# A change to a kernel

A Trainium2 kernel in raw Bass. Each change is traced through the code before it is run; then its result is given, and at the end why.

## The inputs

From the reference program:

~~~python
D_MODEL = 1024
BATCH = 1
SEQ = 256
DEPTH = 2
N_MEM = 256
RMS_EPS = 1e-6
MAX_POS_OFFSET = 1024
MASK_VALUE = -1e30
SSM_GROUPS = 32
SSM_GROUP_CH = 16
SSM_WIDTH = SSM_GROUPS * SSM_GROUP_CH
SSM_STATE = 64
MLA_HEADS = 8
MLA_Q_RANK = 512
MLA_KV_RANK = 256
MLA_NOPE = 64
MLA_ROPE = 32
MLA_V = 64
MLA_WIDTH = MLA_HEADS * MLA_V
ROPE_THETA = 10000.0
Q_BLOCK = 128
HG_HEADS = 4
HG_DK = 128
HG_DV = 128
HG_WIDTH = HG_HEADS * HG_DK
HG_CHUNK = 64
X_HEADS = 4
X_HEAD_DIM = 128
X_WIDTH = X_HEADS * X_HEAD_DIM
D_FF = -(-(8 * D_MODEL) // (3 * 256)) * 256
N_BRANCH = 3
IN_SPLITS = [SSM_WIDTH, MLA_Q_RANK, MLA_KV_RANK, MLA_ROPE,
             HG_HEADS * HG_DK, HG_HEADS * HG_DK, HG_HEADS * HG_DV, HG_HEADS * HG_DV,
             N_BRANCH * D_MODEL]
D_IN = sum(IN_SPLITS)
HEAD_DIM = 64
A_HEADS = 8
A_KV = 1
A_WINDOW = 128
A_QBLOCK = 128
B_HEADS = 8
B_KV = 2
CMP_LEN = 32
CMP_STRIDE = 16
CMP_HIDDEN = 256
SLC_LEN = 64
SLC_TOPN = 8
WIN_LEN = 512
B_QBLOCK = 128
C_HEADS = 16
def setup_inputs(seed=0):
    out = dict(first_inputs(seed))
    for name, value in second_inputs(seed + 1).items():
        if name != "x":
            out[name + "_2"] = value
    return out
def setup_inputs(seed=0):
    import zlib
    import numpy as np
    out = dict(_drawn_inputs(seed))
    spreads = {}
    factors = {'ssm_lam_re': 64.0,
     'ssm_lam_im': 3.712,
     'ssm_b_re': 5.275,
     'ssm_b_im': 5.169,
     'ssm_c_re': 5.256,
     'ssm_c_im': 5.194,
     'ssm_log_step': 3.943,
     'mla_q_norm': 8.0,
     'mla_kv_norm': 4.61,
     'norm_cross': 7.441,
     'norm_mem': 4.862,
     'b_ada_2': 8.0,
     'norm_g_2': 8.0,
     'a_sinks_2': 22.211,
     'cmp_pe_k_2': 8.0,
     'cmp_w1_k_2': 5.437,
     'cmp_w2_k_2': 5.116,
     'cmp_pe_v_2': 8.0,
     'final_g_2': 7.38}
    for name, (base, spread) in spreads.items():
        noise = np.random.default_rng([zlib.crc32(name.encode()), seed]).standard_normal(out[name].shape)
        drawn = base * np.exp(spread * noise) if base else spread * noise
        out[name] = __import__('jax').numpy.asarray(drawn.astype(out[name].dtype))
    for name, factor in factors.items():
        out[name] = (out[name] * factor).astype(out[name].dtype)
    return out
~~~

## The kernel

This version passes the check below. Parts that the changes do not touch are left out, as marked.

~~~python
from contextlib import ExitStack
import itertools
import math
import numpy as np
import concourse.bass as bass
from concourse import mybir
F32 = mybir.dt.float32
I32 = mybir.dt.int32
U8 = mybir.dt.uint8
ALU = mybir.AluOpType
ACT = mybir.ActivationFunctionType
AXX = mybir.AxisListType.X
P = 128
S = 256
TT = S // P
# ... lines 16 to 36 left out
QK = NOPE + ROPE
# ... lines 38 to 46 left out
CMP_N, CMP_L, CMP_S, CMP_H = 15, 32, 16, 256
# ... lines 48 to 51 left out
def shape_constants():
# ... lines 53 to 55 left out
    parts["ident"] = np.eye(P)
# ... lines 57 to 74 left out
    last = (np.arange(CMP_N) * CMP_S + CMP_L - 1)[None, None, :]
    parts["cmpmask"] = np.where(tok >= last, 0.0, NEG).reshape(P, -1)
# ... lines 77 to 79 left out
    at, cols, n = {}, [], 0
    for name, a in parts.items():
        at[name] = (n, n + a.shape[1])
# ... lines 83 to 90 left out
_, CONST_AT, _ = shape_constants()
NCONST = max(b for _, b in CONST_AT.values())
ROWS = {}
for _name, _n in (("mix", 8), ("cross", 8), ("mem", 8), ("ffn", 8), ("qn", 4), ("kvn", 2), ("gn", 1),
                  ("d", 4), ("lre", 16), ("lim", 16), ("lb0", 4), ("lb1", 4), ("c", 8), ("b_ada", 24)):
    ROWS[_name] = (sum(n for _, n in ROWS.values()), _n)
NROWS = sum(n for _, n in ROWS.values())
class Jobs:
    def __init__(self, names, work_done, work_free, bank, first=0):
        self.at = {n: first + i for i, n in enumerate(names)}
        assert len(self.at) == len(names)
# ... lines 102 to 105 left out
    def begin(self, pe, name, early=False):
# ... lines 107 to 109 left out
        else:
            while self.next in self.begun:
                self.next += 1
            assert n == self.next, (name, n, self.next)
# ... lines 114 to 117 left out
    def full(self, eng, name):
        n = self.at[name]
        eng.wait_ge(self.done, n + 1)
        return self.bank(n % len(self.free))
# ... lines 122 to 126 left out
class Ring:
    def __init__(self, pieces, landed, done, ring):
        self.pieces, self.landed, self.done, self.ring = pieces, landed, done, ring
        self.at = {p[0]: i for i, p in enumerate(pieces)}
        assert len(self.at) == len(pieces)
    def start(self, eng, n):
        _, src, kt, cols, _, _ = self.pieces[n]
# ... lines 134 to 142 left out
    def load(self, sp, before, first, summed):
        for n, (key, *_) in enumerate(self.pieces):
# ... lines 145 to 154 left out
    def arrived(self, eng, key):
# ... lines 156 to 158 left out
        _, _, kt, cols, _, _ = self.pieces[n]
# ... lines 160 to 165 left out
class Signals(dict):
    def __init__(self, stage, new):
        self.stage, self.new = stage, new
    def __missing__(self, name):
        self[name] = self.new(f"{name} {self.stage}".replace(" ", "_"))
# ... lines 171 to 178 left out
class Attention:
    def __init__(self, units, jobs, ojobs, sems, probs, turned, stats, ident, base=0):
        self.u, self.jobs, self.ojobs = units, jobs, ojobs
        self.negmax_ready, self.rows_ready = sems
        self.probs, self.turned, self.stats, self.ident = probs, turned, stats, ident
        self.steps = len(units) + LAG + 1
        self.base = base
    def stat(self, i, kind):
        c = 8 * (i % 4) + 2 * kind
        return self.stats[:, c:c + 2]
    def pe(self, nc, pe, i, between):
        if i < len(self.u):
            u = self.u[i]
            b = self.jobs.begin(pe, f"{u['name']} scores")
# ... lines 193 to 198 left out
        if 0 <= i - LAG < len(self.u):
            j = i - LAG
            u = self.u[j]
            b = self.jobs.begin(pe, f"{u['name']} turned")
            pe.wait_ge(self.rows_ready, self.base + j + 1)
            for t in range(TT):
                for s in range(-(-u["keys"][t] // P)):
                    n = min(P, u["keys"][t] - s * P)
                    ins = nc.tensor.transpose(b[0:n, s * S + t * P:s * S + (t + 1) * P],
                                              self.probs[:, j % PROBS, t, s * P:s * P + n], self.ident)
            ins.then_inc(self.jobs.done, 1)
        if 0 <= i - LAG - 1 < len(self.u):
            j = i - LAG - 1
            u = self.u[j]
            ojob, half, first, last = u["out"]
            if half == 0 and first:
                self.obank = self.ojobs.begin(pe, ojob)
            b = self.obank[:, half * S:half * S + S]
            self.jobs.evacuated(pe, f"{u['name']} turned")
# ... lines 218 to 220 left out
            for s, v in enumerate(vs):
                n = v.shape[0]
                t0 = P if s and u["keys"][0] <= P else 0
                ins = nc.tensor.matmul(b[:, t0:S], v, self.turned[0:n, j % 2, s, t0:S],
                                       start=first and s == 0, stop=last and s == len(vs) - 1)
            if half == u["halves"] - 1 and last:
                ins.then_inc(self.ojobs.done, 1)
    def act(self, nc, act, i):
        if 0 <= i - LAG < len(self.u):
            j = i - LAG
            u = self.u[j]
            b = self.jobs.full(act, f"{u['name']} turned")
            n = min(P, u["keys"][0])
            ins = nc.scalar.activation(self.turned[0:n, j % 2, 0, :], b[0:n, 0:S], ACT.Copy)
            if u["keys"][1] > P:
                t0 = P if u["keys"][0] <= P else 0
                ins = nc.scalar.activation(self.turned[:, j % 2, 1, t0:S], b[:, S + t0:2 * S], ACT.Copy)
            self.jobs.release(ins, f"{u['name']} turned")
        if i < len(self.u):
            u = self.u[i]
            b = self.jobs.full(act, f"{u['name']} scores")
# ... lines 242 to 244 left out
            for t in range(TT):
                n = u["keys"][t]
                ins = nc.scalar.activation(self.probs[:, i % PROBS, t, 0:n], b[:, t * S:t * S + n], ACT.Exp,
                                           bias=self.stat(i, 1)[:, t:t + 1], scale=u["scale"],
                                           accum_out=self.stat(i, 2)[:, t:t + 1])
            self.jobs.release(ins, f"{u['name']} scores")
    def dve(self, nc, dve, link, i):
        if i < len(self.u):
            u = self.u[i]
            b = self.jobs.full(dve, f"{u['name']} scores")
# ... lines 255 to 270 left out
                ins = nc.vector.tensor_scalar(self.stat(i, 1), most, -u["scale"], None, ALU.mult)
            elif u.get("floor") is not None:
                link(ins)
                ins = nc.vector.tensor_scalar(self.stat(i, 1), most, u["floor"], None, ALU.min)
            ins.then_inc(self.negmax_ready, 1)
        if 0 <= i - 1 < len(self.u):
            u = self.u[i - 1]
            den, inv = self.stat(i - 1, 2), self.stat(i - 1, 0)
            self.jobs.evacuated(dve, f"{u['name']} scores")
            if u.get("sink") is not None:
                link(nc.vector.tensor_tensor(den, den, self.stat(i - 1, 3), ALU.add))
            elif u.get("floor") is not None:
                link(nc.vector.tensor_scalar(den, den, 0.5, None, ALU.max))
            link(nc.vector.reciprocal(inv, den))
            for t in range(TT):
                row = self.probs[:, (i - 1) % PROBS, t, 0:u["keys"][t]]
                if u.get("gate") is not None:
                    ins = nc.vector.tensor_scalar(row, row, inv[:, t:t + 1], u["gate"][:, t:t + 1], ALU.mult, ALU.mult)
                else:
                    ins = nc.vector.tensor_scalar(row, row, inv[:, t:t + 1], None, ALU.mult)
            ins.then_inc(self.rows_ready, 1)
        if 0 <= i - LAG - 1 < len(self.u):
            u = self.u[i - LAG - 1]
            ojob, half, first, last = u["out"]
            if half == u["halves"] - 1 and last:
                b = self.ojobs.full(dve, ojob)
                self.ojobs.release(u["store"](nc, b), ojob)
PAIR_LAG = 2
class PairAttention:
# ... lines 300 to 317 stand in the diff
            return [(self.psum[:, b[0]:b[0] + 2, :], slice(0, 2))]
        return [(self.psum[:, b[n]:b[n] + 1, :], slice(n, n + 1)) for n in range(2)]
# ... lines 320 to 329 stand in the diff
    def outputs(self, nc, pe, j):
        u = self.u[j]
        ojob, first, last = u["out"]
        if first:
            self.obank = self.ojobs.begin(pe, ojob)
        vs = u["v"]
        for s in range(len(vs)):
            self.jobs.evacuated(pe, f"{u['name']} turned {s}")
        if "v_wait" in u:
            u["v_wait"](pe)
        for s, v in enumerate(vs):
            n = v[0].shape[0]
            for h in range(2):
                ins = nc.tensor.matmul(self.obank[64 * h:64 * h + 64, s * P:S], v[h], self.column(j, s)[0:n, h, :],
                                       start=first and s == 0, stop=last and s == len(vs) - 1)
        if last:
            ins.then_inc(self.ojobs.done, 1)
    def scores(self, nc, pe, which):
        banks = {}
        for i in which:
            banks[i] = [self.jobs.begin(pe, f"{self.u[i]['name']} scores {n}") for n in range(2)]
            self.u[i]["wait"](pe)
        last = len(self.u[which[0]]["parts"]) - 1
        for at in range(last + 1):
            for group in [which] if at else [(i,) for i in which]:
                for t in range(TT):
                    for i, h in itertools.product(group, range(2)):
                        q, k = self.u[i]["parts"][at]
                        n = self.u[i]["keys"][t]
                        ins = nc.tensor.matmul(banks[i][h][:, t * S:t * S + n], q(h, t), k(h, n), start=at == t == 0,
                                               stop=at == last and t == TT - 1)
                        if at == last and t == TT - 1:
                            ins.then_inc(self.jobs.done, 1)
    def turn(self, nc, pe, j):
        u = self.u[j]
        for s in range(-(-u["keys"][1] // P)):
            b = self.jobs.begin(pe, f"{u['name']} turned {s}")
            if s == 0:
                pe.wait_ge(self.rows_ready, self.base + j + 1)
            n = min(P, u["keys"][1] - s * P)
            for h in range(2):
                for t in range(TT):
                    if u["keys"][t] > s * P:
                        at = h * S + t * P if s == 0 else h * P
                        ins = nc.tensor.transpose(b[0:n, at:at + P],
# ... lines 375 to 384 stand in the diff
            b = self.jobs.full(act, f"{u['name']} turned {s}")
            n = min(P, u["keys"][1] - s * P)
            width = 256 if s else 512
            ins = nc.scalar.activation(self.column(j, s)[0:n], b[0:n, 0:width].rearrange("p (h t) -> p h t", h=2),
                                       ACT.Copy)
            self.jobs.release(ins, f"{u['name']} turned {s}")
    def exponentials(self, nc, act, i):
        u = self.u[i]
        self.jobs.full(act, f"{u['name']} scores 1")
        act.wait_ge(self.negmax_ready, self.base + i + 1)
        for h in range(2):
            b = self.bank(u["name"], h)
            if u.get("sink") is not None:
                nc.scalar.activation(self.stat(i, 3)[:, h, :], self.stat(i, 1)[:, h, :], ACT.Exp, bias=u["sink"](h))
            for t in range(TT):
                n = u["keys"][t]
                ins = nc.scalar.activation(self.row(i, h, t, n), b[:, t * S:t * S + n], ACT.Exp,
                                           bias=self.stat(i, 1)[:, h, t:t + 1],
                                           accum_out=self.stat(i, 2)[:, h, t:t + 1])
            self.jobs.release(ins, f"{u['name']} scores {h}")
    def dve(self, nc, dve, link, v, between=None):
        for i in visit(v - 2, len(self.u)):
            self.stored(nc, dve, i)
        for i in visit(v, len(self.u)):
            self.maxima(nc, dve, link, i)
        if between:
            between()
        for i in visit(v, len(self.u)):
            self.rows_normed(nc, dve, link, i)
    def maxima(self, nc, dve, link, i):
        u = self.u[i]
        views = self.banks(u["name"])
        self.jobs.full(dve, f"{u['name']} scores 1")
# ... lines 418 to 441 left out
    def rows_normed(self, nc, dve, link, i):
        u = self.u[i]
        den, inv = self.stat(i, 2), self.stat(i, 0)
        for n in range(2):
            self.jobs.evacuated(dve, f"{u['name']} scores {n}")
# ... lines 447 to 460 left out
    def stored(self, nc, dve, j):
        u = self.u[j]
        ojob, first, last = u["out"]
        if last:
            b = self.ojobs.full(dve, ojob)
            self.ojobs.release(u["store"](nc, b), ojob)
# ... lines 467 to 469 left out
def visit(v, of):
    return [i for i in (2 * v, 2 * v + 1) if 0 <= i < of]
def visit_jobs(units, fill):
    names = []
    for v, filling in enumerate(fill):
        for i in visit(v - 1, len(units)):
            names += [f"{units[i]} turned {s}" for s in range(1 if units[i].endswith("cmp") else 2)]
        for i in visit(v, len(units)):
            names += [f"{units[i]} scores {n}" for n in range(2)]
        names += [x for x in filling if not x.startswith(("silu", "part", "more"))]
    return names
def tensor_helpers(nc, pe, jobs, ojobs, ring, m):
    ones, ident = m["const"]("ones"), m["const"]("ident")
# ... lines 483 to 491 left out
    def sum_squares_after(name, source, squares, before, summed, nth, outputs, between=None):
# ... lines 493 to 538 left out
    def ada(layer, n):
        b = jobs.begin(pe, f"ada{layer}{n}")
        w = [ring.arrived(pe, f"ada{layer}{n}.{h}") for h in range(2)]
        for h in range(2):
            for k in range(4):
                ins = nc.tensor.matmul(b[32 * k:32 * k + 32, :], m["c_wide"][:, 4 * h + k, :], w[h][:, k, :],
                                       start=h == 0, stop=h == 1)
        close(ins)
    def ada_turned(layer, n):
        b = ojobs.begin(pe, f"ada{layer}{n} turned")
        jobs.evacuated(pe, f"ada{layer}{n}")
        for i in range(4):
            ins = nc.tensor.transpose(b[:, i * P:(i + 1) * P], m["ada_rows"][(6 * layer + n) % ADA_SLOTS][:, i * P:(i + 1) * P],
                                      ident)
        ins.then_inc(ojobs.done, 1)
    return close, sum_squares, sum_squares_after, transposed, natural, sum_summed, ada, ada_turned
def ada_store(V, dve, link, m, ojobs, layer, n):
    name = f"ada{layer}{n} turned"
# ... lines 557 to 559 left out
    at = ROWS["b_ada"][0] + 4 * n
    link(V.tensor_tensor(m["ada"][:, 24 * layer + 4 * n:24 * layer + 4 * n + 4], m["ada_sum"],
# ... lines 562 to 578 left out
def attention_jobs(units, fill=None):
    names = []
    for i in range(len(units) + LAG + 1):
        if i < len(units):
            names.append(f"{units[i]} scores")
        names += (fill or {}).get(i, [])
        if 0 <= i - LAG < len(units):
            names.append(f"{units[i - LAG]} turned")
# ... lines 587 to 630 left out
def layer_plan(layer, before):
# ... lines 632 to 639 left out
    for step in SSM_STEPS:
        what, n = step.split() if " " in step else (step, "")
        if what == "bu":
            assert (before + len(names)) % WORK_BANKS in (0, 1, 2, 4), (layer, n, before + len(names))
# ... lines 644 to 651 left out
    for _, turned, scored, fill in MLA_VISITS:
        names += [f"{MLA_UNITS[i]} turned {s}" for i in turned for s in range(2)]
        names += [f"{MLA_UNITS[i]} scores {n}" for i in scored for n in range(2)] + fill
# ... lines 655 to 659 left out
    names += [f"ada{l}{n}" for l, n in ADA_GAP[layer]]
# ... lines 661 to 663 left out
def layer_o_plan(layer):
    names = ["square latents", "hg out 0", "hg out 1", "ssm out 0", "ssm out 1"] + [f"mla heads{c}" for c in range(4)]
    names += ["square xc", "mem heads0", "mem heads1", "square xf"]
    return names + [f"ada{l}{n} turned" for l, n in ADA_GAP[layer]]
def layer_pieces(a, layer):
    out = []
    def piece(key, w, k0, kt, c0, cols, last, of=layer):
        source = [w[of, k0 * P:(k0 + kt) * P, c0:c0 + cols].rearrange("(k p) n -> p k n", p=P)]
        out.append((key, source, kt, cols, last, 1))
    def wide(key, w, c0, cols, last, of=layer):
        for h in range(2):
            piece(f"{key}.{h}", w, 4 * h, 4, c0, cols, last, of)
# ... lines 676 to 715 left out
    for l, n in ADA_GAP[layer]:
        wide(f"ada{l}{n}", a["w_ada_2"], 512 * n, 512, f"ada{l}{n}", l)
# ... lines 718 to 726 left out
        at, n = ROWS[name]
# ... lines 728 to 753 left out
def first_block_layer(nc, block, layer, a, m, sems, books):
# ... lines 755 to 760 left out
    psum = m["psum"]
    jobs, ojobs, ring = books[layer]
    jobs_before = books[layer - 1][0] if layer else None
    const, ident, ones = m["const"], m["const"]("ident"), m["const"]("ones")
    xT, hT, memT, par, sm = m["xT"], m["hT"], m["memT"], m["par"][layer], m["small"]
    G, QKr, SCR = m["G"], m["QK"], m["SCR"]
# ... lines 767 to 777 left out
    def later_mem(k):
        return SCR[:, S * k:S * k + S] if k < 4 else SCR[:, 2048 + S * (k - 4):2048 + S * (k - 3)]
# ... lines 780 to 793 left out
    A0 = SCR[:, 0:1024].rearrange("p (h t) -> p h t", t=S)
    A1 = SCR[:, 1024:1536].rearrange("p (h t) -> p h t", t=P)
    near = SCR[:, 2560:3072].rearrange("p (h t n) -> p h t n", h=HG_H, t=TT)
    hv = SCR[:, 1536:2560].rearrange("p (t n) -> p t n", t=TT)
    Bm = [SCR[:, 2560 + 512 * i:3072 + 512 * i] for i in range(2)]
    Cm = [SCR[:, 3584 + 512 * i:4096 + 512 * i] for i in range(2)]
    rot = [SCR[:, 2560 + 1024 * i:3584 + 1024 * i].rearrange("p (j c t) -> p j c t", j=2, c=2) for i in range(2)]
    products = [[x.rearrange("p (j c t) -> p j c t", j=2, c=2) for x in xs] for xs in (
        [m["vx"][:, :, :].rearrange("p t n -> p (t n)"), m["vm"][:, :, :].rearrange("p t n -> p (t n)")],
        [SCR[:, 0:1024], SCR[:, 1024:2048]], [QKr[:, 2048:3072], QKr[:, 3072:4096]])]
    ql_sq = SCR[:, 3072:4096].rearrange("p (k n) -> p k n", n=S)
    kv_sq = m["vm"][:, 1, :].rearrange("p (k n) -> p k n", n=S)
    swapped = SCR[:, 2048:2560]
    sg = [SCR[:, 512 * i:512 * i + 512] for i in range(2)]
    tmp = [SCR[:, 1024 + 512 * i:1536 + 512 * i] for i in range(2)]
    probs, turned = m["probs"], m["turned"]
# ... lines 810 to 812 left out
    def col(name, i=0, n=1):
        at, _ = ROWS[name]
# ... lines 815 to 827 left out
    one, two, three, four = (SCR[:, 3072 + 256 * i:3328 + 256 * i] for i in range(4))
    whole = SCR[:, 0:1024].rearrange("p (g m n t) -> p g m n t", g=2, m=2, n=2)
    gained_square, nfinal = m["gained_square"], m["nfinal"]
    tails = [SCR[:, 1024:1408], SCR[:, 1408:1792], kv.rearrange("p k t -> p (k t)")[:, 0:384], SCR[:, 4608:4992]]
    gate_mixed = [x.rearrange("p (k n) -> p k n", n=P) for x in (
        QKr[:, 1536:2048], QKr[:, 3072:3584], QKr[:, 3584:4096], SCR[:, 2048:2560])]
# ... lines 834 to 837 left out
    early_one, early_two, early_four = (SCR[:, 4096:4352], SCR[:, 4352:4608],
# ... lines 839 to 843 left out
    def early_sums(eng, key):
        first = SCR[:, 3072:4096] if key == "hi" else vx[:, :, :].rearrange("p t n -> p (t n)")
# ... lines 846 to 853 left out
    def gate_sums(eng, u):
# ... lines 855 to 857 left out
        else:
            first, second = (SCR[:, 2560 + 1024 * i:3584 + 1024 * i].rearrange("p (k g n) -> p k g n", g=2, n=P)
# ... lines 860 to 863 left out
    cross_mixed = {"vx": [vm[:, 0, :], vm[:, 1, :], kv.rearrange("p k t -> p (k t)"), SCR[:, 2048:2560]],
# ... lines 865 to 881 left out
        at = down_half(half, g)
# ... lines 883 to 919 left out
    att_sems = (negmax_ready, rows_ready)
    mla = PairAttention(mla_units, jobs, ojobs, att_sems, psum, m["pair_scratch"], m["stats"], ident, base=layer * UNITS)
    mem = Attention(mem_units, jobs, ojobs, att_sems, probs, turned, m["stats"], ident,
                    base=layer * UNITS + len(mla_units))
    @block.tensor
    def _(pe):
        (close, sum_squares, sum_squares_after, transposed, natural, sum_summed, ada,
# ... lines 927 to 929 left out
        def params():
            b = jobs.begin(pe, "params")
            pe.wait_ge(sig["steps_spread"], 1)
            nc.tensor.transpose(b[:, 0:NROWS], rows[0:NROWS, :], ident[0:NROWS, 0:NROWS])
            close(nc.tensor.transpose(b[:, P:P + NPAIR], srows, ident[0:NPAIR, 0:NPAIR]))
        def next_params():
            b = jobs.begin(pe, "next params")
            if layer == 0:
                pe.wait_ge(next_sig["steps_spread"], 1)
                nc.tensor.transpose(b[:, 0:NROWS], rows[0:NROWS, :], ident[0:NROWS, 0:NROWS])
                close(nc.tensor.transpose(b[:, P:P + NPAIR], srows, ident[0:NPAIR, 0:NPAIR]))
            else:
                pe.wait_ge(next_sig["rows_in"], 16 * NPARAM2)
                close(nc.tensor.transpose(b[:, 0:NROWS2], m["rows2"][0:NROWS2, :], ident[0:NROWS2, 0:NROWS2]))
        def turned_in(name, src, which, times=1):
            for c in which:
# ... lines 946 to 948 left out
                for _, i, t in itertools.product(range(times), range(2), range(TT)):
                    k = 2 * c + i
                    ins = nc.tensor.transpose(b[:, i * S + t * P:i * S + (t + 1) * P],
                                              src[:, t, k * P:(k + 1) * P], ident)
# ... lines 953 to 987 left out
        for n, part in enumerate(("re", "im")):
            b = jobs.begin(pe, f"bT {part}")
            pe.wait_ge(sig["b_made"], n + 1)
            for i in range(4):
                ins = nc.tensor.transpose(b[:, i * P:(i + 1) * P], Bm[n][:, i * P:(i + 1) * P], ident)
            close(ins)
        for n, part in enumerate(("re", "im")):
            b = jobs.begin(pe, f"cT {part}")
            pe.wait_ge(sig["c_made"], n + 1)
            for i in range(4):
                ins = nc.tensor.transpose(b[:, i * P:(i + 1) * P], Cm[n][:, i * P:(i + 1) * P], ident)
# ... lines 999 to 1206 left out
        for outputs, turned, scored, names in MLA_VISITS:
            for i in outputs:
                mla.outputs(nc, pe, i)
            for i in turned:
                mla.turn(nc, pe, i)
            if scored:
                mla.scores(nc, pe, scored)
# ... lines 1214 to 1279 left out
        def adaption(i):
            if layer == i == 0:
                pe.wait_ge(sig["c_spread"], 1)
            ada(*ADA_GAP[layer][i])
# ... lines 1284 to 1320 left out
        for u in range(FF_STEPS + DOWN_STEPS):
            down = u >= FF_STEPS
            banks, left_of = {}, {job: len(made) for job, made in PRODUCTS.items()}
            for job, p in FIRST_DOWN_ORDER if u == FF_STEPS else ORDER:
# ... lines 1325 to 1335 left out
                for at, left, right, first, last in (down_operands if down else ff_operands)(u, p):
                    at += S * i
                    ins = nc.tensor.matmul(banks[job][:, at:at + P], left, right, start=first, stop=last)
# ... lines 1339 to 1344 left out
    def _(act):
# ... lines 1346 to 1353 left out
        def root(dst, name, columns, n, book=jobs):
            b = book.full(act, name)
            return approximate_root(nc, dst, b[:, columns], n, m["eps"])
# ... lines 1357 to 1521 left out
        for _, turned, scored, _ in MLA_VISITS:
            for i in turned:
                mla.copies(nc, act, i)
            for i in scored:
# ... lines 1526 to 1562 left out
        def ada_copy(l, n):
            copy(f"ada{l}{n}", m["ada_rows"][(6 * l + n) % ADA_SLOTS])
# ... lines 1565 to 1592 left out
    def _(pool):
# ... lines 1594 to 1613 left out
        nc.gpsimd.memset(SCR[:, 2560:3072], 0.0).then_inc(sig["attn_cleared"], 1)
    @block.vector
    def _(dve):
        link = Chain(dve, dve_step)
        V = nc.vector
        def refine(name, nth, parts, book=jobs, scratch=m["newton"], signal="root"):
            b = book.full(dve, name)
            dve.wait_ge(sig[signal], nth)
            for at, r, n in parts:
                ins = refine_root(V, link, b[:, at], r, scratch[:, 0:at.stop - at.start], n)
# ... lines 1624 to 1641 left out
        def norm_memory(place, of, signal):
            at, _ = ROWS["mem"]
# ... lines 1644 to 1954 left out
        def scan(p):
# ... lines 1956 to 1962 left out
            b = psum[:, bank:bank + 2, :].rearrange("p j (c t) -> p j c t", c=2)
# ... lines 1964 to 2014 left out
        def mix_gate_tokens(which, to=gate_mixed):
# ... lines 2016 to 2061 left out
        for _, turned, scored, _ in MLA_VISITS:
            for i in scored:
                mla.maxima(nc, dve, link, i)
            if scored:
                u = scored[0] // 2
# ... lines 2067 to 2071 left out
                for i in scored:
# ... lines 2073 to 2135 left out
        def residual(prefix, before=None):
# ... lines 2137 to 2332 left out
A_UNITS = [f"a{c}" for c in range(4)]
B_UNITS = [f"b{c} {branch}" for c in range(4) for branch in ("slc", "win", "cmp")]
AB_UNITS = A_UNITS + B_UNITS
C_UNITS = [f"c{c}" for c in range(8)]
AB_FILL = [["kvc", "ks", "vs"],
           ["qb0", "hidden v", "hidden k"],
           ["hidden v turned", "hidden k turned", "qb1", "k cmp", "v cmp"],
# ... lines 2340 to 2357 left out
SECOND_O = [f"ada{l}{n} turned" for l, n in ADA_FIRST] + [f"a heads{c}" for c in range(4)]
SECOND_O += ["b heads0", "b heads1", "ada11 turned", "ada12 turned", "b heads2", "b heads3", "ada13 turned", "square 2"]
SECOND_O += [f"ada1{n} turned" for n in (4, 5)] + [f"c heads{c}" for c in range(8)] + ["square 3"]
# ... lines 2361 to 2363 left out
for _name, _n in (("nfinal", 8), ("ng0", 8), ("ng1", 8), ("final", 8), ("pe_k", 16), ("pe_v", 16)):
    ROWS2[_name] = (sum(n for _, n in ROWS2.values()), _n)
NROWS2 = sum(n for _, n in ROWS2.values())
def second_plan():
    names = ["ada04", "square 0", "square 1", "ada05", "ada10", "qa0", "qa1", "ka"]
    names += ["kw", "va", "vw"] + visit_jobs(AB_UNITS, AB_FILL)
    names += [f"even out{c}" for c in range(4)]
    names += ["ada14", "ada15", ] + ODD_FIRST
    names += visit_jobs(C_UNITS, C_FILL)
    names += [f"odd out{c}" for c in range(5)] + [f"final{n}" for n in range(4)]
    return names
def second_pieces(a):
    out = []
    def piece(key, w, k0, kt, c0, cols, last, of=0):
        source = [w[of, k0 * P:(k0 + kt) * P, c0:c0 + cols].rearrange("(k p) n -> p k n", p=P)]
        out.append((key, source, kt, cols, last, 1))
    def wide(key, w, c0, cols, last, of=0):
        for h in range(2):
            piece(f"{key}.{h}", w, 4 * h, 4, c0, cols, last, of)
    def ada(layer, n):
        wide(f"ada{layer}{n}", a["w_ada_2"], 512 * n, 512, f"ada{layer}{n}", layer)
    for part in ADA_FIRST:
        ada(*part)
    w = a["w_in_even_2"]
    wide("qa", w, E_QA, 512, "qa1")
    wide("kva", w, E_KA, 128, "ka")
    wide("kvwg", w, E_KW, 280, "vw")
    wide("kvcs", w, E_KC, 512, "vs")
    wide("qb", w, E_QB, 512, "qb1")
    for x in "vk":
# ... lines 2394 to 2402 stand in the diff
        ada(1, n)
    w = a["w_in_odd_2"]
    def seven(key, w, c0):
        for h in range(2):
            piece(f"{key}.{h}", w, 4 * h, 4, c0, 512, f"{key.upper()} {'cd'[h]}")
    wide("q0", w, 0, 512, "q1")
    wide("k0", w, 1024, 512, "k1")
    seven("v0", w, 2048)
    seven("z0", w, 3072)
    wide("q1", w, 512, 512, "q3")
    wide("k1", w, 1536, 512, "k3")
    seven("v1", w, 2560)
    seven("z1", w, 3584)
    for n in range(2):
        wide(f"odd out{n}", a["w_out_odd_2"], 512 * n, 512, f"odd out{(1, 4)[n]}")
    return out
NPARAM2 = len(ROWS2)
def load_second_params(eng, a, m, param_in):
    rows = m["rows2"]
    def param(dst, src):
        eng.dma_start(dst, src).then_inc(param_in, 16)
    def row(name, src):
        at, n = ROWS2[name]
        param(rows[at:at + n, :], src)
    vec = "(a p) -> a p"
    row("nfinal", a["norm_final"].rearrange(vec, p=P))
    row("ng0", a["norm_g_2"][0].rearrange(vec, p=P))
    row("ng1", a["norm_g_2"][1].rearrange(vec, p=P))
    row("final", a["final_g_2"].rearrange(vec, p=P))
    row("pe_k", a["cmp_pe_k_2"][0].rearrange("(m l) d -> m (l d)", l=2))
    row("pe_v", a["cmp_pe_v_2"][0].rearrange("(m l) d -> m (l d)", l=2))
def second_block(nc, block, a, m, sems, books, out):
# ... lines 2435 to 2439 left out
    psum = m["psum"]
    jobs, ojobs, ring = books[DEPTH]
    const, ident, ones = m["const"], m["const"]("ident"), m["const"]("ones")
    xT, hT, par, rstd, rows, ada = m["xT"], m["hT"], m["par2"], m["rstd"], m["rows2"], m["ada"]
    G, QKr, SCR = m["G"], m["QK"], m["SCR"]
    probs, turned = m["probs"], m["turned"]
# ... lines 2446 to 2448 left out
    turn = [x.rearrange("p (n t) -> p n t", t=S) for x in (
        SCR[:, 0:512], m["braw"][:, :, :, :].rearrange("p c j h -> p (c j h)"),
# ... lines 2451 to 2477 left out
    def col(name, i=0, n=1):
        at, _ = ROWS2[name]
# ... lines 2480 to 2503 left out
                jobs.evacuated(pe, x)
        return wait
    def copied(*names):
        def wait(pe):
            for x in names:
                jobs.evacuated(pe, x)
        return wait
    a_units = [unit(A_UNITS[c], c, qa, kA, causal + [(lambda b: b[:, :, S:S + P],
                                                      const("window").unsqueeze(1).broadcast_to([P, 2, P]))],
                    [vA[:, s, :] for s in range(TT)], (f"a heads{c}", True, True), raw_store(a_out, c),
                    wait=roped(1, "va"), sink=lambda h, c=c: sinks[:, 2 * c + h:2 * c + h + 1],
                    floor=minus_sinks[:, 2 * c:2 * c + 2].unsqueeze(2).broadcast_to([P, 2, TT])) for c in range(4)]
    b_units = []
    cmpmask = const("cmpmask").rearrange("p (t n) -> p t n", t=TT).unsqueeze(1).broadcast_to([P, 2, TT, CMP_N])
    for c in range(4):
        g = c // 2
        for i, (k, v) in enumerate(((kS[:, g, :], [vS[:, s, g, :] for s in range(TT)]),
                                    (kW[:, g, :], [vW[:, s, g, :] for s in range(TT)]),
                                    (kC[:, g * CMP_N:(g + 1) * CMP_N], [vC[:, g, :]]))):
            more = dict(keys=(CMP_N, CMP_N), floor=-LOWEST) if i == 2 else {}
            masks = [(lambda b: b.rearrange("p h (t k) -> p h t k", t=TT)[:, :, :, 0:CMP_N], cmpmask)] if i == 2 \
                else causal
            b_units.append(unit(B_UNITS[3 * c + i], c, qb, k, masks, v, (f"b heads{c}", i == 0, i == 2), stored(4, c),
                                gate=lambda h, c=c, i=i: gl[:, :, 3 * (2 * c + h) + (i + 1) % 3],
                                wait=roped(3 + g, *(("k cmp",) if i == 2 else ())),
                                v_wait=copied(("vs", "vw", "v cmp")[i]), **more))
    c_units = [unit(C_UNITS[c], c, qO, kO[:, c, :], causal, [vO[:, s, c * P:(c + 1) * P] for s in range(TT)],
                    (f"c heads{c}", True, True), stored(0, c),
                    wait=roped(5 + c // 2),
# ... lines 2533 to 2541 stand in the diff
        parts = halves_moved["x"] + halves_moved["mem"]
        for n in (1, 3):
            jobs.evacuated(sp, f"final{n}")
            at = slice(256 * (n - 1), 256 * (n - 1) + 512)
            sp.dma_start(out[0, P:2 * P, at], o_nat[:, 1, at]).then_inc(parts[n], 16)
        for n in range(4):
            sp.wait_ge(parts[n], 32)
    @block.tensor
    def _(pe):
        (close, sum_squares, sum_squares_after, transposed, natural, sum_summed, ada,
         ada_turned) = tensor_helpers(nc, pe, jobs, ojobs, ring, m)
        def pair(n):
            return (2 * P * (n % 2), 2 * P * (n % 2) + P)
        def wide(key):
            return [f"{key}.0", f"{key}.1"]
        ada(*ADA_FIRST[0])
        sum_summed("square 0", lambda k: hT[:, k, :], sig["squares"], sig["summed"])
        sum_summed("square 1", m["gained_square"], sig["gained"], sig["gained_summed"])
        ada(*ADA_FIRST[1])
        ada(*ADA_FIRST[2])
        for part in ADA_FIRST[0:2]:
            ada_turned(*part)
        for n in range(2):
            transposed(f"qa{n}", wide("qa"), pair(n), hT, KT,
                       tile_ready=(sig["normed"], 0) if n == 0 else None)
        transposed("ka", wide("kva"), (0,), hT, KT, (P,))
        transposed("kw", wide("kvwg"), (0,), hT, KT, (P,))
        b = jobs.begin(pe, "va")
        jobs.evacuated(pe, "ka")
        for t in range(TT):
            ins = nc.tensor.transpose(b[:, t * S:t * S + 64], va_turned[64:P, t * P:(t + 1) * P], ident[64:P, 64:P])
# ... lines 2573 to 2584 left out
        def hidden_turned(n, x):
            b = jobs.begin(pe, f"hidden {x} turned")
# ... lines 2587 to 2591 left out
        def k_cmp():
            b = jobs.begin(pe, "k cmp")
            pe.wait_ge(sig["small_in"], 16 * 5)
            jobs.evacuated(pe, "hidden k turned")
# ... lines 2596 to 2599 left out
        def v_cmp():
            b = jobs.begin(pe, "v cmp")
            jobs.evacuated(pe, "hidden v turned")
# ... lines 2603 to 2626 left out
        def ab_fill(i):
            for name in AB_FILL[i]:
# ... lines 2629 to 2631 left out
                if name.startswith("ada"):
                    ada(1, int(name[4]))
                elif name.startswith("part ada"):
# ... lines 2635 to 2657 left out
        for v in att_ab.visits:
            att_ab.pe(nc, pe, v)
# ... lines 2660 to 2663 left out
        def last_output(prefix, name, before, nth, between=None):
# ... lines 2665 to 2667 left out
        last_output("even", "square 2", 4, 2, lambda: ada(1, 4))
        ada(1, 5)
# ... lines 2670 to 2713 left out
        for v in att_c.visits:
            att_c.pe(nc, pe, v)
# ... lines 2716 to 2721 left out
        def final(n):
            half, t = divmod(n, 2)
            b = jobs.begin(pe, f"final{n}")
            for i in range(4):
                pe.wait_ge(sig["gained_out"], (1, 1, 2, 2, 3, 3, 4, 5)[4 * half + i])
                ins = nc.tensor.transpose(b[:, i * P:(i + 1) * P], hT[:, 4 * half + i, t * P:(t + 1) * P], ident)
# ... lines 2728 to 2744 left out
    def _(act):
        link = Chain(act, act_step)
        def copy(name, dst, c0=0, width=2 * S, rows_=P, func=ACT.Copy, last=True, scale=1.0):
# ... lines 2748 to 2751 left out
            if last:
                jobs.release(ins, name)
        def turned_pairs(job, of, n=0, tiles=2, rows_=P, scale=1.0):
            r = TURNS.index(of)
            if r >= len(turn) and job == of:
                act.wait_ge(sig["turns_used"], r - len(turn) + 1)
            b = jobs.full(act, job)[:, 0:tiles * S].rearrange("p (n t) -> p n t", t=S)
            for at in range(0, rows_, 64):
                nc.scalar.activation(turn[r % len(turn)][at:at + 32, n:n + tiles, :], b[at + 32:at + 64], ACT.Copy,
                                     scale=-scale)
                nc.scalar.activation(turn[r % len(turn)][at + 32:at + 64, n:n + tiles, :], b[at:at + 32], ACT.Copy,
# ... lines 2763 to 2773 left out
        def ada_copy(layer, n, slot_before=None):
            if slot_before:
                ojobs.full(act, f"ada{slot_before} turned")
            copy(f"ada{layer}{n}", m["ada_rows"][(6 * layer + n) % ADA_SLOTS])
        def shifted(layer):
            for k in range(KT):
                act.wait_ge(sig["scaled"], KT * layer + k + 1)
                nc.scalar.activation(hT[:, k, :], hT[:, k, :], ACT.Identity,
                                     bias=ada[:, 24 * layer + k:24 * layer + k + 1]).then_inc(sig["normed"], 1)
# ... lines 2783 to 2820 left out
        def ab_fill(i):
            for name in AB_FILL[i]:
# ... lines 2823 to 2827 left out
                elif name.startswith("ada"):
                    n = int(name[4])
                    ada_copy(1, n, {1: None, 2: None, 3: "04"}[n])
                elif name == "kvc":
                    turned_pairs("kvc", "kvc", tiles=1)
                    copy("kvc", raw[:, 0, :], 0, S, last=False)
# ... lines 2834 to 2853 left out
        for v in att_ab.visits:
            att_ab.act(nc, act, v)
# ... lines 2856 to 2878 left out
        for v in att_c.visits:
            att_c.act(nc, act, v)
# ... lines 2881 to 2894 left out
    def _(dve):
        link = Chain(dve, dve_step)
        V = nc.vector
        def gains(n):
            link(V.tensor_scalar(gs[:, 8 * n:8 * n + 8], ada[:, 24 * n + 8:24 * n + 16], 1.0, None, ALU.add))
# ... lines 2900 to 2919 left out
        def residual(prefix, layer, before, all_tiles, after=None):
            for c, tiles in enumerate(all_tiles):
# ... lines 2922 to 2924 left out
                for i, k in enumerate(range(tiles.start, tiles.stop)):
                    ins = V.scalar_tensor_tensor(out=xT[:, k, :], in0=b[:, i * S:(i + 1) * S],
                                                 scalar=ada[:, 24 * layer + 16 + k:24 * layer + 17 + k],
# ... lines 2928 to 2944 left out
        def rope(name, x, rows_=P):
            n, sw = x.shape[1], turn[TURNS.index(name) % len(turn)]
# ... lines 2947 to 2993 left out
        for v in att_ab.visits:
# ... lines 2995 to 2998 left out
            att_ab.dve(nc, dve, link, v, (lambda: windows(1)) if v == 0 else None)
# ... lines 3000 to 3080 left out
        for v in att_c.visits:
            if v in (2, 4):
                dve.wait_ge(sig["silu"], 2 + v // 2)
            att_c.dve(nc, dve, link, v)
# ... lines 3085 to 3101 left out
def load_weights(nc, block, a, m, sems, ring):
# ... lines 3103 to 3105 left out
    def _(sp):
# ... lines 3107 to 3140 left out
def build(nc, a, out):
    with ExitStack() as ctx:
        def sb(name, shape, dt=F32):
            return ctx.enter_context(nc.sbuf_tensor(name, shape, dt))
        def sem(name):
            return ctx.enter_context(nc.semaphore(name))
        m = {}
        m["const_tile"] = sb("const", [P, NCONST])[:, :]
        m["levels"] = sb("levels", [P, HALF * len(LEVELS)], U8)[:, :]
        m["reset"] = sb("reset", [P, 4 * (CHUNK + 1)])[:, :]
        m["const"] = lambda name: m["const_tile"][:, CONST_AT[name][0]:CONST_AT[name][1]]
        m["ring"] = sb("ring", [P, RING, 2048])
        for name in ("xT", "hT", "memT"):
            m[name] = sb(name, [P, KT, S])[:, :, :]
        m["G"] = sb("G", [P, 6176])
        m["QK"] = sb("QK", [P, 4096])
        m["SCR"] = sb("SCR", [P, 5120])
        m["par"] = [sb(f"par{n}", [P, NROWS + NPAIR]) for n in range(DEPTH)]
        m["c_wide"] = sb("c_wide", [P, KT, 32])[:, :, :]
        m["ada"] = sb("ada", [P, 48])[:, :]
        m["rows"] = sb("rows", [P, P])
        m["rows2"] = sb("rows2", [NROWS2, P])
        m["par2"] = sb("par2", [P, NROWS2])
        m["flag"] = sb("flag", [P, 1])[:, :]
        m["srows"] = sb("srows", [NPAIR, P])[:, :]
        m["steps_in"] = sb("steps_in", [NPAIR, 2])[:, :]
        m["small"] = sb("small", [P, 16 * 23])
        m["ada_sum"] = m["small"][:, 288:292]
        m["eps"] = sb("eps", [P, 1])[:, :]
        m["halfpi"] = sb("halfpi", [P, 1])[:, :]
        m["round"] = sb("round", [P, 1])[:, :]
        m["rstd"] = sb("rstd", [P, 2 * S])[:, :]
# ... lines 3173 to 3179 stand in the diff
        for name in ("uT", "ql", "kx"):
            m[name] = sb(name, [P, 4, S])[:, :, :]
        m["kv"] = sb("kv", [P, 2, S])[:, :, :]
        m["krope"] = sb("krope", [P, S])[:, :]
        for name in ("vx", "vm"):
            m[name] = sb(name, [P, TT, 512])
        for name, parts in (("bT", 2), ("cT", 3)):
            m[name] = sb(name, [P, parts, 4, P])
        m["braw"] = sb("braw", [P, 2, NPAIR, 16])
        m["craw"] = sb("craw", [P, 2, 4, 64])
        m["rope_cos"] = sb("rope_cos", [P, S])
        m["rope_sin"] = sb("rope_sin", [P, S])
        m["psum"] = ctx.enter_context(nc.psum_tensor("psum", [P, 8, 512], F32))
        m["ada_rows"] = [m["cT"][:, i].rearrange("p a b -> p (a b)") for i in range(3)]
        m["ada_rows"] += [m["bT"][:, i].rearrange("p a b -> p (a b)") for i in range(2)]
        m["sinks"] = m["G"][:, 5536:5544]
        m["w2"] = [m["G"][:, 4736 + 256 * i:4992 + 256 * i].rearrange("p (h n) -> p h n", h=2) for i in range(2)]
        def gained_pair(c):
            if c < 2:
                return m["vx"][:, c, :].rearrange("p (k t) -> p k t", t=S)
            return m["uT"][:, 2 * c - 4:2 * c - 2, :]
        m["gained_pair"] = gained_pair
        m["gained_square"] = lambda k: gained_pair(k // 2)[:, k % 2, :]
        m["nfinal"] = lambda k: m["par2"][:, ROWS2["nfinal"][0] + k:ROWS2["nfinal"][0] + k + 1]
        psum = m["psum"]
        work_free = [sem(f"bank_free{n}") for n in range(WORK_BANKS)]
        o_free = [sem(f"out_bank_free{n}") for n in range(2)]
        landed = [sem(f"weights_landed{n}") for n in range(RING)]
        pe_done, o_done = sem("jobs_done"), sem("out_jobs_done")
        steps = {f"{n}_step": (sem(f"{n}_step"), [0]) for n in ("dve", "act", "pool")}
        sems = {"shared": dict(steps, o_done=o_done, negmax_ready=sem("negmax_ready"), rows_ready=sem("rows_ready"),
                               halves_moved={x: [sem(f"{x}_{half}_moved") for half in range(2)] for x in ("x", "mem")}),
                "named": [Signals(n, sem) for n in range(DEPTH + 1)]}
        books, pieces, before, o_before = [], [], 0, 0
        for stage, (plan, o_plan) in enumerate(plans()):
            jobs = Jobs(plan, pe_done, work_free, lambda b: psum[:, b, :], before)
            ojobs = Jobs(o_plan, o_done, o_free, lambda b: psum[:, WORK_BANKS + b, :], o_before)
            before, o_before = jobs.end, ojobs.end
            for key, src, kt, cols, last, dmas in layer_pieces(a, stage) if stage < DEPTH else second_pieces(a):
                pieces.append((f"{stage} {key}", src, kt, cols, jobs.at[last], dmas))
# ... lines 3220 to 3229 left out
    out, before = [], 0
# ... lines 3231 to 3235 left out
def PHASES():
    return [p for p, _ in plans()]
# ... lines 3238 to 3243 left out
def kernel(**inputs):
# ... lines 3245 to 3248 left out
    consts, _, levels = shape_constants()
# ... lines 3250 to 3257 left out
~~~

## The check

Each version is built for the chip and then run in the instruction-level simulator with its race detector on. The run must end, and the outputs must be finite and agree with the reference within bounds. A version can fail by a data race, a semaphore race, a deadlock, NaN or inf, wrong values, a read of memory that it has not written, or a refusal by the build. The simulator fills memory that was never written with NaN and refuses most reads of bytes that still belong to an earlier tile.

## Change 1, to the kernel above

~~~diff
--- before.py
+++ after.py
@@ -300,18 +300,18 @@
     def __init__(self, units, jobs, ojobs, sems, psum, scratch, stats, ident, base=0):
         self.u, self.jobs, self.ojobs, self.psum = units, jobs, ojobs, psum
         self.negmax_ready, self.rows_ready = sems
-        self.probs, self.turned = scratch
+        self.probs, self.row_slots, self.turned = scratch
         self.stats, self.ident, self.base = stats, ident, base
         self.visits = range(-(-len(units) // 2) + 2)
     def stat(self, i, kind):
         c = 16 * (i % 2) + 4 * kind
         return self.stats[:, c:c + 4].rearrange("p (h t) -> p h t", h=2)
     def row(self, i, h, t, n):
-        at = 768 * (i % (PAIR_LAG + 1)) + (128 * h if t == 0 else 256 + 256 * h)
+        at = 768 * (i % self.row_slots) + (128 * h if t == 0 else 256 + 256 * h)
         return self.probs[:, at:at + n]
     def column(self, i, s):
-        at = 768 * (i % 2) + 512 * s
-        return self.turned[:, at:at + (256 if s else 512)].rearrange("p (h t) -> p h t", h=2)
+        column = self.turned[i % len(self.turned)]
+        return column[:, 512 * s:512 * s + (256 if s else 512)].rearrange("p (h t) -> p h t", h=2)
     def banks(self, name):
         b = [self.jobs.at[f"{name} scores {n}"] % WORK_BANKS for n in range(2)]
         if b[1]:
@@ -320,10 +320,10 @@
     def bank(self, name, n):
         return self.jobs.bank(self.jobs.at[f"{name} scores {n}"] % WORK_BANKS)
     def pe(self, nc, pe, v):
+        for i in visit(v - 1, len(self.u)):
+            self.turn(nc, pe, i)
         for i in visit(v - 2, len(self.u)):
             self.outputs(nc, pe, i)
-        for i in visit(v - 1, len(self.u)):
-            self.turn(nc, pe, i)
         scored = visit(v, len(self.u))
         if scored:
             self.scores(nc, pe, scored)
@@ -375,10 +375,20 @@
                                                   self.row(j, h, t, u["keys"][t])[:, s * P:s * P + n], self.ident)
             ins.then_inc(self.jobs.done, 1)
     def act(self, nc, act, v):
-        for i in visit(v - 1, len(self.u)):
+        turned, scored = visit(v - 1, len(self.u)), visit(v, len(self.u))
+        for i in turned:
+            if i >= len(self.turned) and i != turned[0]:
+                self.column_read(act, i - len(self.turned), scored)
             self.copies(nc, act, i)
-        for i in visit(v, len(self.u)):
+        for i in scored:
             self.exponentials(nc, act, i)
+    def column_read(self, act, j, scored):
+        if scored:
+            self.jobs.full(act, f"{self.u[scored[0]]['name']} scores 0")
+        else:
+            ojob, _, last = self.u[j]["out"]
+            assert last, j
+            self.ojobs.full(act, ojob)
     def copies(self, nc, act, j):
         u = self.u[j]
         for s in range(-(-u["keys"][1] // P)):
@@ -2394,9 +2404,10 @@
         for n in range(2):
             piece(f"w1{x}.{n}", a[f"cmp_w1_{x}_2"], 8 * n, 8, 0, CMP_H, f"hidden {x}")
     wide("zb", w, E_ZB, 512, "zb3")
+    ada(1, 1)
     wide("za", w, E_ZA, 512, "za3")
-    for n in (1, 2, 3):
-        ada(1, n)
+    ada(1, 2)
+    ada(1, 3)
     for n in range(2):
         wide(f"even out{n}", a["w_out_even_2"], 512 * n, 512, f"even out{2 * n + 1}")
     for n in (4, 5):
@@ -2533,9 +2544,9 @@
                     v_wait=lambda pe, c=c: pe.wait_ge(sig["seven_made"], SEVENS.index(f"V{c // 4}") + 1))
                for c in range(8)]
     att_sems = (negmax_ready, rows_ready)
-    att_ab = PairAttention(a_units + b_units, jobs, ojobs, att_sems, psum, m["pair_scratch"], m["stats"], ident,
+    att_ab = PairAttention(a_units + b_units, jobs, ojobs, att_sems, psum, m["visit_scratch"], m["stats"], ident,
                            base=DEPTH * UNITS)
-    att_c = PairAttention(c_units, jobs, ojobs, att_sems, psum, m["pair_scratch"], m["stats"], ident,
+    att_c = PairAttention(c_units, jobs, ojobs, att_sems, psum, m["visit_scratch"], m["stats"], ident,
                           base=DEPTH * UNITS + len(AB_UNITS))
     @block.sync
     def _(sp):
@@ -3173,7 +3184,9 @@
         m["newton"] = m["SCR"][:, 4608:5120]
         m["warm"] = sb("warm", [P, 1])[:, :]
         m["stats"] = sb("stats", [P, 32])
-        m["pair_scratch"] = (m["SCR"][:, 2560:2560 + 768 * (PAIR_LAG + 1)], m["SCR"][:, 512:2048])
+        columns = [m["SCR"][:, at:at + 768] for at in (512, 1280, 2560)]
+        m["pair_scratch"] = (m["SCR"][:, 2560:2560 + 768 * (PAIR_LAG + 1)], PAIR_LAG + 1, columns[:2])
+        m["visit_scratch"] = (m["SCR"][:, 3328:4864], 2, columns)
         m["probs"] = m["SCR"][:, 2048:2048 + 512 * PROBS].rearrange("p (r t k) -> p r t k", r=PROBS, t=TT)
         m["turned"] = m["SCR"][:, 512:1536].rearrange("p (r s t) -> p r s t", r=2, s=TT)
         m["hg"] = sb("hg", [P, 1024])[:, :]
~~~

### Trace

1. The diff, in order.
- `PairAttention.__init__`, `row`, `column`: scratch becomes a triple; row slots are `i % self.row_slots`, columns `i % len(self.turned)`.
- `pe`: `turn` now precedes `outputs`.
- `act`: a wait, `column_read`, is added before the second `copies` of a visit.
- `second_pieces`: the weights of `ada11` move ahead of `za`.
- `att_ab`, `att_c`: use `m["visit_scratch"]`.
- `build`: `pair_scratch` is restated; `visit_scratch` has rows in SCR 3328:4864 and columns at 512, 1280 and 2560.

2. Does `mla` keep its layout? Its triple is (SCR 2560:4864, 3, [512:1280, 1280:2048]). The old `turned` was SCR 512:2048 with a stride of 768, so unit 1 started at 1280, as now. `s` adds 512 inside the slot in both. `MLA_VISITS` calls `outputs`, `turn`, `scores` and `copies` itself and never enters the changed `pe` or `act`. Its addresses and order are unchanged.

3. Do the new areas overlap? Columns take 512:1280, 1280:2048 and 2560:3328; rows take 3328:4096 and 4096:4864. They are disjoint, and their union equals the old union 512:2048 plus 2560:4864. The largest row offset is 768+256+256+256 = 1536, equal to the width 4864-3328. A column ends at 512+256 = 768. Bounds hold, and no SBUF is added.

4. Rows with two slots: can `exponentials(2)` overwrite unit 0's rows before they are turned? At v=1 PE runs turn(0), turn(1), then scores(2,3). ACT runs copies(0) and copies(1), each of which waits in `self.jobs.full(act, f"{u['name']} turned {s}")` for every transpose of that unit, then exponentials(2) and (3). Unit 2 takes slot 0 after turn(0) is done; unit 3 takes slot 1 after turn(1). At v=8 there are no exponentials. DVE's normalisation of unit 0 precedes turn(0) through `rows_ready`. Two slots are enough.

5. Columns with three slots, first unit of a visit. At v=3, copies(4) writes slot 1, last held by unit 1. outputs(1) runs at PE visit 3, since `visit(1)` is (2,3) and `visit(v - 2)` at v=2 is (0,1). Correction: outputs(0,1) run at v=2 and outputs(2,3) at v=3. So unit 1 was read at v=2, before turn(4) at v=3. ACT waits for turn(4). The Trainium skill's TensorE page states that matmuls start and complete in program order, so that wait covers the read. In general the old holder is 2v-5, read at v-1.

6. Second unit of a visit. At v=2, copies(3) writes slot 0, held by unit 0, whose outputs(0) now follow turn(3). turn(3)'s completion proves nothing about it. The condition `i >= len(self.turned) and i != turned[0]` gives 3>=3 and 3 != 2, so `column_read` waits for unit 4's "scores 0", and PE issues those scores after outputs(0,1). The job's increment sits on its last matmul, so outputs(0) is complete. At v=1, unit 1 has no earlier holder. At v=5, unit 9 takes slot 0 from unit 6, read by outputs(6,7) at v=5 before scores(10). The read is ordered.

7. The last visits lack scores. AB has 16 units; at v=8 `turned` is (14,15), and j = 12. `B_UNITS[8]` is "b2 cmp", with `(f"b heads{c}", i == 0, i == 2)`, so `last` is true and the assertion holds. ACT waits on `ojobs.full` of "b heads2", incremented on unit 12's last matmul. C has 8 units; at v=4 i=7, j=4, and its `out` is `(…, True, True)`. Both are covered.

8. Can the new wait close a cycle with the work banks? The psum tensor has 8 banks and `o_free` has 2, so `WORK_BANKS` is 6. Let p be the job number of the first "scores 0" of a visit. `scores` begins all four jobs p..p+3 before any matmul, which needs releases of p-6..p-3. With two non-cmp units turned, p-4 and p-3 are unit 2v-2's two turned jobs, and ACT copies those before `column_read`. With one cmp unit, three turned jobs precede p: p-3 is "turned 0" of unit 2v-2 whichever of the two is cmp. The cmp indices are 6, 9, 12 and 15, never two in a visit. The jobs of unit 2v-1 are never needed before p is done. The margin is exact, but no cycle arises.

9. Can `turn` before `outputs` block? Turned jobs need banks of earlier visits, released by ACT exponentials or copies, or by fill work. `rows_ready` for 2v-1 is raised by DVE at visit v-1, before DVE's `stored` at v. `outputs` waits for turned copies of units 2v-4 and 2v-3, made by ACT at v-1. At v=8 the output-bank begin for unit 13 needs the bank two ojobs back, "ada12 turned", which precedes "b heads2" in `SECOND_O`. Its release code is partly left out, but its order relative to outputs is unchanged. Job begins keep their order too: `outputs` begins only ojobs, and turned still precedes scores in `jobs`.

10. Does a roped wait depend on the delayed copy? The scores' `wait` needs roping and evacuations such as "k cmp", whose ACT fill work comes before this visit. Only copies of 2v-1 moved behind scores, and the next reader is outputs(2v-1) at v+1. The first use of `v_wait` "v cmp" is unit 6, at v=5, after fill 2. Nothing printed loops back.

11. Who else touches SCR? `m["newton"]` is 4608:5120 and now overlaps rows of unit 1 at v=0, formerly unit 2 at v=1. ACT's exponential waits for `negmax_ready`, raised by DVE in a later linked maximum, after the earlier refinement on that queue. Column 2560:3328 now lives until outputs(14) at v=9, longer than unit 15's row did there. "even out" is completed after those outputs on PE, so work waiting on it is later. Other second-block views of SCR are partly left out; the printed `turn[0]` is 0:512, disjoint.

12. Weight order. `ada11`'s two pieces precede `za`'s. Pieces are found by key in `self.at`, and each carries its own last job, `jobs.at[last]`. Slots and landed counts follow the new index for both loader and reader. `RING`, the middle of `AB_FILL` and the load loop are left out, so whether za or ada11 is consumed first cannot be read. The swap moves two pieces by two places, and `SECOND_O` places "ada11 turned" between heads1 and heads2. No failure follows.

13. Operands keep their shapes: column s=0 gives h=2, t=256 and s=1 gives t=128; ACT writes and PE reads SBUF slices as before. Build objects are legal.

14. The riskiest access is ACT's copy of the second unit into a column whose old holder PE reads after the turn. It is closed by `self.jobs.full(act, f"{self.u[scored[0]]['name']} scores 0")` and the ojob wait at the end. The remaining doubt is the unseen ring order and SCR views. The forecast is a pass.

Verdict before the run: it passes the check (chance of passing: 84 in 100).

### Result

The version passed the check. It also gave the right result on a Trainium2 chip.

## Why change 1 passed

A near version failed with a data race:

~~~text
RaceCondition: Single-core race (core 0)
WRITE(SCR) without proper synchronization with prior op READ(SCR) which is PE instruction #4880, but this WRITE is only synchronized with PE instructions through #4871.
Prior Instruction I-12337 :  PE Matmult wait:S[bank_free4]>=73 out=[dt.float32@psum_set+3584:[[4096, 64], [1, 256]]] in=[dt.float32@SCR_set+512:[[5120, 128], [1, 256]], dt.float32@G_set+2304:[[6176, 128], [1, 64]]] start_tensor_calc=True stop_tensor_calc=False tile_size=(128, 64) tile_position=(0, 0) 
[cut]
~~~

From that version to this one:

~~~diff
--- before.py
+++ after.py
@@ -301,5 +301,5 @@
         self.u, self.jobs, self.ojobs, self.psum = units, jobs, ojobs, psum
         self.negmax_ready, self.rows_ready = sems
-        self.probs, self.turned = scratch
+        self.probs, self.row_slots, self.turned = scratch
         self.stats, self.ident, self.base = stats, ident, base
         self.visits = range(-(-len(units) // 2) + 2)
@@ -308,9 +308,9 @@
         return self.stats[:, c:c + 4].rearrange("p (h t) -> p h t", h=2)
     def row(self, i, h, t, n):
-        at = 768 * (i % (PAIR_LAG + 1)) + (128 * h if t == 0 else 256 + 256 * h)
+        at = 768 * (i % self.row_slots) + (128 * h if t == 0 else 256 + 256 * h)
         return self.probs[:, at:at + n]
     def column(self, i, s):
-        at = 768 * (i % 2) + 512 * s
-        return self.turned[:, at:at + (256 if s else 512)].rearrange("p (h t) -> p h t", h=2)
+        column = self.turned[i % len(self.turned)]
+        return column[:, 512 * s:512 * s + (256 if s else 512)].rearrange("p (h t) -> p h t", h=2)
     def banks(self, name):
         b = [self.jobs.at[f"{name} scores {n}"] % WORK_BANKS for n in range(2)]
@@ -376,8 +376,18 @@
             ins.then_inc(self.jobs.done, 1)
     def act(self, nc, act, v):
-        for i in visit(v - 1, len(self.u)):
+        turned, scored = visit(v - 1, len(self.u)), visit(v, len(self.u))
+        for i in turned:
+            if i >= len(self.turned) and i != turned[0]:
+                self.column_read(act, i - len(self.turned), scored)
             self.copies(nc, act, i)
-        for i in visit(v, len(self.u)):
+        for i in scored:
             self.exponentials(nc, act, i)
+    def column_read(self, act, j, scored):
+        if scored:
+            self.jobs.full(act, f"{self.u[scored[0]]['name']} scores 0")
+        else:
+            ojob, _, last = self.u[j]["out"]
+            assert last, j
+            self.ojobs.full(act, ojob)
     def copies(self, nc, act, j):
         u = self.u[j]
@@ -2535,7 +2545,7 @@
                for c in range(8)]
     att_sems = (negmax_ready, rows_ready)
-    att_ab = PairAttention(a_units + b_units, jobs, ojobs, att_sems, psum, m["pair_scratch"], m["stats"], ident,
+    att_ab = PairAttention(a_units + b_units, jobs, ojobs, att_sems, psum, m["visit_scratch"], m["stats"], ident,
                            base=DEPTH * UNITS)
-    att_c = PairAttention(c_units, jobs, ojobs, att_sems, psum, m["pair_scratch"], m["stats"], ident,
+    att_c = PairAttention(c_units, jobs, ojobs, att_sems, psum, m["visit_scratch"], m["stats"], ident,
                           base=DEPTH * UNITS + len(AB_UNITS))
     @block.sync
@@ -3175,5 +3185,7 @@
         m["warm"] = sb("warm", [P, 1])[:, :]
         m["stats"] = sb("stats", [P, 32])
-        m["pair_scratch"] = (m["SCR"][:, 2560:2560 + 768 * (PAIR_LAG + 1)], m["SCR"][:, 512:2048])
+        columns = [m["SCR"][:, at:at + 768] for at in (512, 1280, 2560)]
+        m["pair_scratch"] = (m["SCR"][:, 2560:2560 + 768 * (PAIR_LAG + 1)], PAIR_LAG + 1, columns[:2])
+        m["visit_scratch"] = (m["SCR"][:, 3328:4864], 2, columns)
         m["probs"] = m["SCR"][:, 2048:2048 + 512 * PROBS].rearrange("p (r t k) -> p r t k", r=PROBS, t=TT)
         m["turned"] = m["SCR"][:, 512:1536].rearrange("p (r s t) -> p r s t", r=2, s=TT)
~~~

The easiest place to break is ACT's write of a turned column while PE may still read its old contents, since `turn` now precedes `outputs`.

The near version has that PE order with two columns, `768 * (i % 2)`. There `copies(2)` waits only for unit 2's transposes, while `outputs(0)` reads the same column after turn(2) and turn(3). The message names the read: a matmul from `SCR_set+512`, the even column, into bank 7. The write is not printed. It is likely the ACT copy of a visit's first unit, part s=0: after its "turned 0" come 2+4+2 transposes if the keys are 128 and 256, then the first output matmul, so 4871+9 = 4880.

Two things close it. With three columns, `self.turned[i % len(self.turned)]` gives the first unit 2v-2 the column of unit 2v-5, read at visit v-1, before the turn that ACT awaits. The second unit 2v-1 takes the column of 2v-4, read in the same visit after the turns. `column_read` makes ACT wait for "scores 0", which PE issues after those outputs, or for the output job when no scores remain. The rule that PE matmuls complete in program order is the Trainium skill's (TensorE page); the missing edge is the message's. Two row slots fit because the turns precede the exponentials.

The trace in hindsight. The forecast was right, for the right cause. Steps 5 and 6 decided it, with 7 for the tail and 8 against a cycle. Step 3 is false: "The largest row offset is 768+256+256+256 = 1536"; the largest offset is 768+256+256 = 1280, and 1536 is the row's end, so its bound holds. Step 5 opens false, "outputs(1) runs at PE visit 3", and corrects itself: it runs at visit 2. Step 12 says that the swap "moves two pieces by two places"; four pieces move by two places, the two of ada11 forward and the two of za back, which does not change its conclusion. The other numbers recount correctly. Steps 9, 11 and 12 rested partly on left-out lines: release code, other SCR views, `RING` and the load order. The simulator pass settles those doubts for its check, and the chip run gave the right result.

To carry over. When a reader on PE is moved behind later PE work, check for each reused buffer whether the writer's wait names that read's own job or one issued after that read, separately for the first unit, the second unit and the final visit with no scores.
